# A change to a kernel

A Trainium2 kernel in raw Bass. Each change is traced through the code before it is run; then its result is given, and at the end why.

## The inputs

From the reference program:

~~~python
D_MODEL = 1024
BATCH = 1
SEQ = 256
DEPTH = 2
N_EVEN = (DEPTH + 1) // 2
N_ODD = DEPTH // 2
POOL_DIM = D_MODEL // 2
POOL_WINDOWS = (2, 4, 8, 16)
N_POOL_GROUPS = len(POOL_WINDOWS)
POOL_GROUP_DIM = POOL_DIM // N_POOL_GROUPS
MLA_HEADS = 8
QK_NOPE_DIM = 64
QK_ROPE_DIM = 32
QK_DIM = QK_NOPE_DIM + QK_ROPE_DIM
V_HEAD_DIM = 64
Q_LORA_RANK = 256
KV_LORA_RANK = 128
ROPE_BASE = 10000.0
Q_BLOCK = 128
EVEN_IN_DIM = POOL_DIM + Q_LORA_RANK + KV_LORA_RANK + QK_ROPE_DIM
EVEN_MIX_DIM = POOL_DIM + MLA_HEADS * V_HEAD_DIM
LRU_WIDTH = D_MODEL
LRU_HEADS = 4
LRU_HEAD_DIM = LRU_WIDTH // LRU_HEADS
CONV_WIDTH = 4
LRU_C = 8.0
MEM_TOKENS = 256
MEM_HEADS = 4
MEM_HEAD_DIM = D_MODEL // MEM_HEADS
D_FF = -(-8 * D_MODEL // (3 * 256)) * 256
RMS_EPS = 1e-6
NEG_INF = -1e30
CHUNK = 64
N_MIXERS = 2
N_HEADS = 16
HEAD_DIM = D_MODEL // N_HEADS
IDX_HEADS = 8
IDX_DIM = 64
TOPK_MAX = 256
ROPE_THETA = 10000.0
SSM_GROUP = 16
N_GROUPS = D_MODEL // SSM_GROUP
SSM_STATE = 64
def setup_inputs(seed=0):
    out = dict(first_inputs(seed))
    for name, value in second_inputs(seed + 1).items():
        if name != "x":
            out[name + "_2"] = value
    return out
def setup_inputs(seed=0):
    import zlib
    import numpy as np
    out = dict(_drawn_inputs(seed))
    spreads = {}
    factors = {'ev_norm': 3.595,
     'ev_pool_scale': 3.606,
     'ev_q_norm': 8.0,
     'ev_kv_norm': 7.825,
     'od_norm': 5.236,
     'od_b_rgate': 8.0,
     'od_b_igate': 8.0,
     'xa_norm_x': 8.0,
     'xa_norm_mem': 8.0,
     'ffn_norm': 2.735,
     'norm_mix_2': 5.742,
     'norm_ffn_2': 6.466,
     'attn_q_gain_2': 8.0,
     'attn_k_gain_2': 8.0,
     'ssm_a_re_2': 64.0,
     'ssm_a_im_2': 37.552,
     'ssm_log_dt_2': 45.096,
     'ssm_b_re_2': 48.36,
     'ssm_b_im_2': 49.944,
     'ssm_c_re_2': 49.672,
     'ssm_c_im_2': 54.312,
     'ffn_conv_b_2': 6.893}
    for name, (base, spread) in spreads.items():
        noise = np.random.default_rng([zlib.crc32(name.encode()), seed]).standard_normal(out[name].shape)
        drawn = base * np.exp(spread * noise) if base else spread * noise
        out[name] = __import__('jax').numpy.asarray(drawn.astype(out[name].dtype))
    for name, factor in factors.items():
        out[name] = (out[name] * factor).astype(out[name].dtype)
    return out
~~~

## The kernel

This version passes the check below. Parts that the changes do not touch are left out, as marked.

~~~python
from contextlib import ExitStack
import concourse.bass as bass
import numpy as np
from concourse import mybir
F32 = mybir.dt.float32
I32 = mybir.dt.int32
ALU = mybir.AluOpType
ACT = mybir.ActivationFunctionType
AX = mybir.AxisListType
P = 128
S = 256
D = 1024
KD = D // P
FF = 2816
KF = FF // P
MLA_H, NOPE, ROPE, VH = 8, 64, 32, 64
MEM_H, MEM_D = 4, 256
DSA_H, DSA_D, IDX_H = 16, 64, 8
STATE_TILES = 32
TOPK = 64
RING = 4
SLOT = 1024
EPS = 1e-6
NEG = -1e30
PICKED = -3e38
ROUND = 12582912.0
LOG2E = 1.4426950408889634
LN2_HI, LN2_LO = 0.693359375, -2.12194440e-4
TWO_PI = [6.28125, float(np.float32(2 * np.pi - 6.28125) // 2.0**-21 * 2.0**-21)]
TWO_PI.append(2 * np.pi - TWO_PI[0] - TWO_PI[1])
STAGES = [
    ("ev_in", 8, 8), ("xk0", 8, 8), ("q_up", 2, 8), ("xv0", 4, 2), ("kv_up", 1, 6), ("pool", 1, 4), ("xv0b", 4, 2),
    ("att0", 0, 4),
    ("ev_out", 8, 8), ("xq0", 8, 8), ("att1", 0, 8), ("xo0", 8, 8),
    ("up0", 44, 44), ("down0", 24, 8),
    ("od_xb", 8, 8), ("gates", 4, 16), ("od_gate", 8, 8), ("od_out", 8, 8),
    ("xq1", 8, 8), ("ada_rows0", 0, 1), ("xk1", 8, 8), ("xv1", 4, 2), ("xv1b", 4, 2), ("ada_cols0", 0, 1), ("att2", 0, 8),
    ("xo1", 8, 8),
    ("up1", 44, 44), ("ada_rows1", 0, 1), ("down1", 24, 8), ("ada_cols1", 0, 1),
    ("dki", 1, 1), ("dqi", 4, 4), ("dwi", 0, 1), ("dk", 8, 8), ("dq", 8, 8), ("dv", 4, 2), ("dvb", 4, 2), ("att3", 0, 8),
    ("do", 8, 8),
    ("up2", 44, 44), ("down2", 24, 8),
    ("s5", 0, 8), ("glu", 16, 16),
    ("up3", 44, 44), ("down3", 24, 8),
]
SLOT0, TILE0 = {}, {}
_s = _t = 0
for _name, _n, _m in STAGES:
    SLOT0[_name], TILE0[_name] = _s, _t
    _s, _t = _s + _n, _t + _m
NSLOTS = -(-_s // RING) * RING
COUNT = {name: (n, m) for name, n, m in STAGES}
ADA_TWICE = (3, 5, 8, 12, 15, 18)
ADA_UP0 = (0, 1, 1) + tuple(k for k in range(2, 21) if k not in (9, 17))
ADA_SLOTS = [
    ("ev_out", range(8)), ("xq0", (1, 2, 3, 4, 5, 6, 7, 7)), ("xo0", range(8)),
    ("up0", [2 * k + e for e, k in zip((0, 0, 1) + (0,) * 17, ADA_UP0)]),
    ("od_xb", (0, 1)),
    ("xq1", (0, 1)), ("xk1", range(8)), ("xv1", range(8)), ("xo1", range(0, 8, 2)),
    ("up1", [2 * k + e for k in range(22) for e in range(2 if k in ADA_TWICE else 1)]),
]
ADA_AFTER = [SLOT0[_name] + i for _name, _at in ADA_SLOTS for i in _at]
N_ADA = len(ADA_AFTER)
assert N_ADA == 96 and ADA_AFTER == sorted(ADA_AFTER)
N_WIDE = 44
ADA_HOME = [a % (4 if a < N_WIDE else 2) for a in range(N_ADA)]
ADA_TURN = [ADA_HOME[:a].count(ADA_HOME[a]) + 1 for a in range(N_ADA)]
ADA_FREE = [max((b + 1 for b in range(a) if ADA_HOME[b] == ADA_HOME[a]), default=0) for a in range(N_ADA)]
FAST = [(f"down{i}", 4, 3) for i in range(4)]
CHUNK0, FAST_SLOT = {}, {}
_chunks = 0
for _name, _m, _c in FAST:
    CHUNK0[_name] = _chunks
# ... lines 74 to 86 stand in the diff
PARTS0, _n = {}, 0
for _name in ("q_up", "kv_up", "pool", "gates"):
    PARTS0[_name] = _n
    _n += COUNT[_name][1]
COLS = [
    ("ev_norm", 8), ("pool_scale", 4), ("q_norm", 2), ("kv_norm", 1), ("od_norm", 8), ("conv_w", 32),
    ("conv_b", 8), ("b_r", 8), ("b_i", 8), ("lam", 8), ("xa_x", 16), ("xa_mem", 16), ("ffn_norm", 16),
    ("final_norm", 8), ("c", 8), ("ada_b", 96), ("norm_mix", 16), ("norm_ffn", 16), ("q_gain", 1),
    ("k_gain", 1), ("d_skip", 8), ("fconv_w", 2 * 3 * 44), ("fconv_b", 88), ("w_i", 64),
    ("a_re", 32), ("a_im", 32), ("log_dt", 32),
    ("ident", 128), ("headsum", 128), ("turn", 128), ("tri", 384), ("chunk", 384), ("freq", 2), ("sign", 1),
    ("pool_inv", 64), ("time", 256), ("pick", 63), ("wi_sum", 8),
]
COL0, _n = {}, 0
for _name, _m in COLS:
    COL0[_name] = _n
    _n += _m
NCOLS = _n
FIRST_COLS = 16
CHUNK = 4
CHUNKS = S // CHUNK
S5_ORDER = list(reversed(range(KD)))
EV_ORDER = (7, 5, 3, 1, 6, 4, 2, 0)
HEADS = (MLA_H, MEM_H, MEM_H, DSA_H)
class Attention:
    def __init__(self, n, causal, scale, heads_per_tile, tiles_per_head):
        self.n, self.causal, self.scale = n, causal, scale
        self.heads, self.unit0 = HEADS[n], sum(HEADS[:n])
        self.tile0 = TILE0[f"att{n}"]
        self.heads_per_tile, self.tiles_per_head = heads_per_tile, tiles_per_head
        self.keys = (P, S) if causal else (S, S)
        self.first = (0, self.keys[0])
        self.width = sum(self.keys)
        self.turned_at = {(0, 0): 0, (0, 1): P, (1, 1): S} if causal else \
            {(c, b): c * S + b * P for c in range(2) for b in range(2)}
    def tiles(self, h):
        return [self.tile0 + self.tiles_per_head * h + i for i in range(self.tiles_per_head)]
ATT = [
    Attention(0, True, (NOPE + ROPE) ** -0.5, 2, 1),
    Attention(1, False, MEM_D**-0.5, 1, 2),
    Attention(2, False, MEM_D**-0.5, 1, 2),
    Attention(3, True, DSA_D**-0.5, 2, 1),
]
class Link:
    def __init__(self, eng, sem):
        self.eng, self.sem, self.n = eng, sem, 0
    def __call__(self, ins):
        self.n += 1
        ins.then_inc(self.sem, 1)
        self.eng.wait_ge(self.sem, self.n)
def at(buf, k, n=1, lo=0, hi=P):
    if isinstance(k, int):
        return buf[lo:hi, k * S:(k + n) * S]
    return buf[lo:hi, bass.ds(k * S, n * S)]
def build_program(nc, stream, ada_in, ssm_in, cols_in, x_in, mem_in, pos_in, out):
    with ExitStack() as ctx:
        def sb(name, width, dt=F32):
            return ctx.enter_context(nc.sbuf_tensor(name, [P, width], dt))
        def sem(name):
            return ctx.enter_context(nc.semaphore(name))
        ring = [sb(f"ring{i}", SLOT) for i in range(RING)]
        cols = sb("cols", NCOLS)
        ones = sb("ones", P)
        X = sb("X", KD * S)
# ... lines 151 to 214 left out
        acc_free = sem("acc_free")
# ... lines 216 to 318 left out
        def mid_sum_homes(i, c):
            first = probs if c == 0 else (M, chunk_tab, None, M)[i] if c == 1 else None
            if first is not None:
# ... lines 322 to 338 left out
        def sum_uses(name, n, e):
            return 4 * (CHUNK0[name] + n) + sum_order(n).index(e) + 1
# ... lines 341 to 348 left out
        def _(sp):
# ... lines 350 to 381 left out
            for n, k in enumerate(DOWN_ORDER):
# ... lines 383 to 386 left out
        def _(pe):
# ... lines 388 to 397 left out
            def bank_free(tile):
                pe.wait_ge(acc_free, tile + 1)
            def product(dst, w, src, cols_per=P, first=True, last=True, fresh=None, order=None):
                order = order or range(len(src) - 1, -1, -1)
                for n, (k, r) in enumerate((k, src[k]) for k in order):
                    if fresh is not None and n % 2 == 0:
# ... lines 404 to 407 left out
            def first_tile(name, src, arrived, base):
                w = slot_in(name, 0)
                bank_free(TILE0[name])
# ... lines 411 to 415 left out
            def linear(name, src, fresh=None, first=0, between=None, order=None):
                n = COUNT[name][0]
                for k in range(first, n):
                    w = slot_in(name, k)
                    bank_free(TILE0[name] + k)
                    b = acc[(TILE0[name] + k) % 4]
                    product(b[:, 0:S], w, [at(src, i) for i in range(KD)], fresh=fresh if k == first else None,
                            order=order if k > first else None).then_inc(slot_used, 1)
# ... lines 424 to 440 left out
            def lead(tiles, src, width=S, last=KD - 1, whole=False, second=None):
                before = outs[0]
                outs[0] += 4
                for j, (name, tile) in enumerate(tiles):
                    w = slot_in(name, tile)
                    t = TILE0[name] + tile
                    bank_free(t)
# ... lines 448 to 457 left out
            def late_lead(tiles, src, width=S, whole=False, second=None):
                before = outs[0]
                outs[0] += 4
                for js, rows in ((range(2), DOWN_ORDER[0:6]), (range(2), DOWN_ORDER[6:8]), (range(2, len(tiles)), DOWN_ORDER)):
                    for j in js:
# ... lines 463 to 465 left out
                        bank_free(t)
                        for k in rows:
# ... lines 468 to 470 left out
                            mm = nc.tensor.matmul(acc[t % 4][:, 0:width], w[:, k * P:(k + 1) * P], src(k, width),
                                                  start=k == 0, stop=k == DOWN_ORDER[-1])
                        if rows[-1] == DOWN_ORDER[-1]:
                            mm.then_inc(slot_used, 1)
                        elif j == 1:
                            sums(DOWN_ORDER[-1], whole, second)
                return before
            def value_rows(name, src, n):
                t, k = TILE0[name], n % 8
                if k == 0:
                    bank_free(t + 1)
# ... lines 482 to 517 left out
            def down(name):
                i = int(name[-1])
                for j in range(4):
                    t = TILE0[name] + 2 * j
                    bank_free(t + 1)
# ... lines 523 to 533 left out
                            pe.wait_ge(s5_local, 8)
                        block_product(a[:, 0:P], w[:, 0:h * P], x[0][0], first=first)
                        block_product(a[:, 2 * P:3 * P], w[:, h * P:2 * h * P], x[1][0])
                        if j == 0:
                            pe.wait_ge(mid_sums, 3 * i + c + 1)
                        if c < 2:
                            block_product(b[:, P:2 * P], w2[:, h * P:2 * h * P], d4, first=first).then_inc(slot_used, 2)
                        for e in sum_order(3 * j + c):
                            if c == 2 and e == 0:
                                block_product(b[:, P:2 * P], w2[:, h * P:2 * h * P], d4, first=first).then_inc(slot_used, 2)
                            dst, d = ((b[:, 0:P], d3), (b[:, 2 * P:3 * P], x[0][1]), (a[:, P:2 * P], d2), (corner, x[1][1]))[e]
                            pe.wait_ge(weight_sums, 4 * n + e + 1)
                            block_product(dst, summed_weights(name, 3 * j + c)[e], d, first=first and j == 3 and e == 3,
                                          last=last and e in ((1, 2, 3) if j == 3 else (1, 3))).then_inc(weight_sums_used, 1)
            def ada_rows_of(layer):
                pe.wait_ge(ada_summed, layer + 1)
                t = TILE0[f"ada_rows{layer}"]
                bank_free(t)
                for r in range(12):
                    for e in range(4):
                        n = 12 * e + r
                        mm = nc.tensor.matmul(acc[t % 4][32 * e:32 * e + 32, 0:P], col("pick", 31 - r, 32),
                                              ada_acc[:, n * P:(n + 1) * P], start=r == 0, stop=r == 11)
                mm.then_inc(ada_turn, 1)
            def ada_cols_of(layer):
                pe.wait_ge(ada_rows_out, layer + 1)
                t = TILE0[f"ada_cols{layer}"]
                bank_free(t)
                nc.tensor.transpose(acc[t % 4][:, 0:P], ada_rows[:], ident).then_inc(ada_turn, 1)
            def added_product(dst, w, x, first=False):
                for k in range(len(x)):
                    mm = nc.tensor.matmul(dst, w[:, k * P:(k + 1) * P], x[k], start=first and k == 0, stop=k == len(x) - 1,
                                          skip_group_check=True)
                return mm
            def token_tiles(src, e, half):
                return [src[:, (4 * e + k) * S + half * HALF:(4 * e + k) * S + half * HALF + HALF] for k in range(4)]
            def quick_pair(name, j, src):
                q, t = QUICK_AT[name, j], TILE0[name] + 2 * j
                w, w2 = slot_in(name, 2 * j), slot_in(name, 2 * j + 1)
                bank_free(t + 1)
                a, b = acc[t % 4], acc[(t + 1) % 4]
                chain, side, lower = a[:, P:2 * P], b[:, 0:P], b[:, P:2 * P]
                s1, s2, s3, s4 = quick_weights(q)
                t1, t2, t3, t4 = ([home[:, k * P:(k + 1) * P] for k in range(4)] for home in token_homes)
                added_product(chain, w[:, 0:512], token_tiles(src, 0, 0), first=True).then_inc(pair_steps, 1)
                added_product(side, w[:, 512:1024], token_tiles(src, 1, 0), first=True).then_inc(slot_used, 1)
                if j == QUICK[name][0]:
                    pe.wait_ge(token_sums, list(QUICK).index(name) + 1)
                pe.wait_ge(pair_sums, 4 * q + 2)
                pe.wait_ge(parts_kept, 4 * q + 1)
                added_product(chain, s2, t2).then_inc(pair_steps, 1)
                pe.wait_ge(pair_sums, 4 * q + 3)
                added_product(lower, s3, t3).then_inc(pair_steps, 1)
                pe.wait_ge(parts_kept, 4 * q + 2)
                added_product(chain, s1, t1).then_inc(pair_steps, 1)
                pe.wait_ge(parts_kept, 4 * q + 3)
                added_product(lower, w2[:, 512:1024], t4).then_inc(slot_used, 1)
                pe.wait_ge(pair_sums, 4 * q + 4)
                pe.wait_ge(parts_kept, 4 * q + 4)
                added_product(chain, s4, token_tiles(src, 1, 1)).then_inc(pair_steps, 1)
            def up(name, fresh, between=None):
                for k in range(2, 44):
                    if (name, k // 2) in QUICK_AT:
                        if k % 2 == 0:
# ... lines 598 to 604 stand in the diff
                        between(k)
            def attention(a, q_of, k_of, v_of, tiles_in):
                n = a.heads
                def scores(h):
                    g = a.unit0 + h
                    pe.wait_ge(acc_free, tiles_in(h))
                    if g >= 2:
                        pe.wait_ge(att_masked, g - 1)
                        pe.wait_ge(att_exp, g - 1)
                    for b in range(2):
                        lo, nk = a.first[b], a.keys[b]
                        qs, ks = q_of(h, b), k_of(h, nk)
                        for i, (q, k) in enumerate(zip(qs, ks)):
                            mm = nc.tensor.matmul(score[g % 2][:, lo:lo + nk], q, k, start=i == 0, stop=i == len(qs) - 1)
                    mm.then_inc(att_scores, 1)
                def turn(h):
                    g = a.unit0 + h
                    pe.wait_ge(att_probs, g + 1)
                    if g >= 2:
                        pe.wait_ge(att_copied, g - 1)
                    for (c, b), to in a.turned_at.items():
                        lo = (g % 3) * 2 * S + a.first[b] + c * P
                        mm = nc.tensor.transpose(turned[g % 2][:, to:to + P], probs[:, lo:lo + P], ident)
                    mm.then_inc(att_turned, 1)
                def weigh(h):
                    g = a.unit0 + h
                    pe.wait_ge(att_copied, g + 1)
                    if h == 0:
                        pe.wait_ge(acc_free, 4 + a.tile0)
                    bank_free(a.tiles(h)[-1])
                    for i, t in enumerate(a.tiles(h)):
                        for c in range(2):
                            to = (g % 2) * 2 * S + c * S
                            mm = nc.tensor.matmul(acc[t % 4][:, 0:S], v_of(h, c, i), probs_t[:, to:to + S],
                                                  start=c == 0, stop=c == 1)
                    mm.then_inc(att_pv, 1)
                for s in range(n + 3):
                    if s < n:
                        scores(s)
                    if 2 <= s < n + 2:
                        turn(s - 2)
                    if s >= 3:
                        weigh(s - 3)
            def pair_attention(a, q_of, k_of, v_of, beside, rows):
                pairs = a.heads // 2
                def scores(p):
                    g = a.unit0 + 2 * p
                    if g:
                        pe.wait_ge(att_masked, g)
                    if g and p == 0:
                        pe.wait_ge(att_exp, g)
                    for b in range(2):
                        lo, nk = a.first[b], a.keys[b]
                        for e in range(2):
                            mm = nc.tensor.matmul(score[e][:, lo:lo + nk], q_of(2 * p + e, b), k_of(2 * p + e, nk),
                                                  start=True, stop=True)
                    mm.then_inc(att_scores, 2)
                def turn(h):
                    g = a.unit0 + h
                    pe.wait_ge(att_probs, g + 1)
                    if g >= 2:
                        pe.wait_ge(att_copied, g - 1)
                    for (c, b), to in a.turned_at.items():
                        lo = (g % 4) * a.width + a.first[b] + c * P
# ... lines 669 to 671 left out
                def weigh(p):
# ... lines 673 to 677 left out
                    if p not in (2, 3):
                        bank_free(t)
# ... lines 680 to 730 left out
            linear("ev_in", H, fresh, first=2, between=memory_sums, order=EV_ORDER)
# ... lines 732 to 738 left out
            for s in range(2):
                w = slot_in("q_up", s)
                for e in range(4):
                    t = TILE0["q_up"] + 4 * s + e
                    bank_free(t)
# ... lines 744 to 752 left out
            for p in range(MLA_H // 2):
                t = TILE0["kv_up"] + p
                bank_free(t)
                product(acc[t % 4][:, 0:S], w[:, p * P:(p + 1) * P], [at(H, 2)]).then_inc(part_done, 1)
            for b in range(2):
                t = TILE0["kv_up"] + MLA_H // 2 + b
                bank_free(t)
# ... lines 760 to 764 left out
            for g in range(4):
                t = TILE0["pool"] + g
                bank_free(t)
# ... lines 768 to 780 left out
            up("up0", lead([("up0", 0), ("up0", 1)], gained_in_ffn))
            down("down0")
            linear("od_xb", H, late_lead([("od_xb", k) for k in range(3)], gained_in_y), first=3)
            for hd in range(4):
                w = slot_in("gates", hd)
                for e in range(4):
                    t = TILE0["gates"] + 4 * hd + e
                    bank_free(t)
# ... lines 789 to 798 left out
            down("down1")
            ada_cols_of(1)
            fresh = late_lead([("dki", 0)] + [("dqi", k) for k in range(3)], gained_in_late, S + 1, second=M)
            def project(name, k, fresh=None):
                w = slot_in(name, k)
                t = TILE0[name] + k
                bank_free(t)
# ... lines 806 to 841 left out
            bank_free(t)
# ... lines 843 to 911 left out
            down("down2")
            sums(DOWN_ORDER[-1])
            def local(n):
                i, t = S5_ORDER[n], TILE0["s5"] + n
                pe.wait_ge(s5_shifted, n + 1)
                bank_free(t)
# ... lines 918 to 960 left out
            def gated(k, first, last):
                w = slot_in("glu", k)
                if first == 0:
                    bank_free(TILE0["glu"] + k)
# ... lines 965 to 1003 left out
            up("up3", lead([("up3", 0), ("up3", 1)], gained_in_ffn, S + 1))
            down("down3")
# ... lines 1006 to 1008 left out
        def _(act):
# ... lines 1010 to 1023 left out
            def norm(src, tiles, first=0, after=None, paired=None):
# ... lines 1025 to 1028 left out
                if after:
                    for n_in, k in enumerate(DOWN_ORDER if paired else range(tiles)):
# ... lines 1031 to 1041 left out
            def double_norm():
# ... lines 1043 to 1045 left out
                for n_in, k in enumerate(DOWN_ORDER):
# ... lines 1047 to 1134 left out
            def swiglu(name, i):
# ... lines 1136 to 1149 left out
                for k in range(2, 23 if i == 0 else 0):
                    t = TILE0[name] + 2 * k
                    if k > 2:
                        act.wait_ge(pair_steps, 5 * QUICK_AT[name, k - 1] + 5)
# ... lines 1154 to 1158 left out
                    if k > 2:
                        act.wait_ge(pair_out, QUICK_AT[name, k - 1] + 1)
                        nc.scalar.activation(at(pair, (k - 1) % 2)[:, 0:HALF], quick_out(QUICK_AT[name, k - 1])[:, 0:HALF],
# ... lines 1162 to 1164 left out
            def keep_parts(name, k, which):
                q, t = QUICK_AT[name, k], TILE0[name] + 2 * k
# ... lines 1167 to 1188 left out
            def quick_conv_ffn(name, layer):
                i = layer + 2
                begin(name)
                def first_tap(k):
                    act.wait_ge(ffn_mid, k + (22 * i + 1))
                    if (name, k) in QUICK_AT:
                        act.wait_ge(pair_out, QUICK_AT[name, k] + 1)
                    for e in range(2):
# ... lines 1197 to 1200 left out
                        elif (name, k) in QUICK_AT:
                            src = at(quick_out(QUICK_AT[name, k]), e)
# ... lines 1203 to 1210 left out
                for k in range(1, 24):
                    quick = (name, k) in QUICK_AT
                    if (name, k - 1) in QUICK_AT:
                        q = QUICK_AT[name, k - 1]
# ... lines 1215 to 1302 left out
            swiglu("up0", 0)
# ... lines 1304 to 1451 left out
            quick_conv_ffn("up3", 1)
# ... lines 1453 to 1472 left out
                ins = g.tensor_scalar(whole[:, st * CHUNKS:(st + 1) * CHUNKS], time, turns_lo[:, st:st + 1], None, ALU.mult)
            own(ins)
            for q in quarters:
                own(g.tensor_tensor(r[:, q], r[:, q], whole[:, q], ALU.add))
            for q in quarters:
                own(g.tensor_scalar(r[:, q], r[:, q], 0.5, -0.5, ALU.min, ALU.max))
            pool.sem_inc(s5_angle, 1)
            pool.wait_ge(s5_kernels, 1)
            own(g.memset(V, 0.0))
            own(g.memset(late[:], 0.0))
            pool.sem_inc(s5_cleared, 1)
        @block.vector
        def _(dve):
            v = nc.vector
            own = Link(dve, dve_own)
            norms = [0]
            outs = [0]
            trig = [0]
            adas = [0]
            squares = [0]
            def begin(name):
                dve.wait_ge(acc_free, 4 + TILE0[name])
            def inverse_root(out, by_sqrt=False):
                first = root[:]
                if by_sqrt:
                    first = out
                    own(v.reciprocal(out, root[:]))
                own(v.tensor_tensor(newton[:], first, first, ALU.mult))
                own(v.scalar_tensor_tensor(newton[:], newton[:], -0.5, variance[:], ALU.mult, ALU.mult))
                own(v.scalar_tensor_tensor(out, newton[:], 1.5, first, ALU.add, ALU.mult))
            def inverse_rms(out, features=D, by_sqrt=False):
                n = norms[0]
                norms[0] += 1
                dve.wait_ge(norm_sums, n + 1)
                v.tensor_scalar(variance[:], stat[:, 0:S], 1.0 / features, EPS, ALU.mult, ALU.add)\
                    .then_inc(norm_vars, 1)
                dve.wait_ge(norm_rstd, n + 1)
                inverse_root(out, by_sqrt)
            def scaled(src, tiles, factor, gain, dst, first=0, to=0, shift=None):
                for lo in reversed(range(0, tiles, 2)):
                    m = min(2, tiles - lo)
                    rows = factor.unsqueeze(1).broadcast_to([P, m, S])
                    mid = at(dst, to + lo, m)
                    own(v.tensor_tensor(by_tile(mid), by_tile(at(src, first + lo, m)), rows, ALU.mult))
                    for k in range(lo, lo + m):
                        x, y = mid[:, (k - lo) * S:(k - lo + 1) * S], at(dst, to + k)
                        ins = v.tensor_scalar(y, x, gain(k), shift(k) if shift else None,
                                              ALU.mult, *((ALU.add,) if shift else ()))
                    outs[0] += 1
                    ins.then_inc(norm_out, 1)
                dve.wait_ge(norm_out, outs[0])
            def norm(src, tiles, gain, dst, first=0, to=0, features=D):
                dve.sem_inc(norm_in, 1)
                squares[0] += 1
                inverse_rms(rstd[:], features, True)
                scaled(src, tiles, rstd[:], gain, dst, first, to)
            def whole_sums():
                squares[0] += 1
                dve.wait_ge(norm_squares, squares[0])
                own(v.tensor_tensor(SQ[:, 0:4 * S], SQ[:, 0:4 * S], SQ[:, 4 * S:8 * S], ALU.add))
                own(v.tensor_tensor(SQ[:, 0:2 * S], SQ[:, 0:2 * S], SQ[:, 2 * S:4 * S], ALU.add))
                dve.sem_inc(norm_summed, 1)
            def add_square(n, order):
# ... lines 1536 to 1545 stand in the diff
                    if dst is not gained_in_late:
                        dve.sem_inc(norm_summed, 1)
            def lead_norm(src, factor, shift=None):
                for lo in reversed(range(0, KD, 2)):
                    for k in (lo, lo + 1):
                        ins = v.tensor_tensor(at(H, k), src(k), factor, ALU.mult)
                        if shift:
                            own(ins)
                            ins = v.tensor_scalar(at(H, k), at(H, k), shift(k), None, ALU.add)
                    outs[0] += 1
                    ins.then_inc(norm_out, 1)
            def by_tile(ap):
                return ap.rearrange("p (k t) -> p k t", t=S)
            def residual(name, slots_per_tile=1, gain=None, adas_with=0, next_gain=None, gained_in=None):
                begin(name)
                for k in range(8):
                    dve.wait_ge(slot_used, RING + SLOT0[name] + slots_per_tile + k * slots_per_tile)
                    b = acc[(TILE0[name] + k) % 4][:, 0:S]
                    if gain is None:
                        v.tensor_tensor(at(X, k), b, at(X, k), ALU.add).then_inc(acc_free, 1)
                    else:
                        v.scalar_tensor_tensor(at(X, k), b, gain(k), at(X, k), ALU.mult, ALU.add)\
                            .then_inc(acc_free, 1)
                    dve.wait_ge(acc_free, 4 + TILE0[name] + k + 1)
                    gain_tile(k, next_gain, gained_in)
                    if k < adas_with:
                        ada(1)
                dve.wait_ge(acc_free, 4 + TILE0[name] + 8)
            def sum_weights(name, n):
                d, s = CHUNK0[name] + n, SLOT0[name] + 2 * n
                m = P * DOWN_TILES[n % 3]
                dve.wait_ge(loaded[s % RING], 16 * (s // RING + 1))
                dve.wait_ge(loaded[(s + 1) % RING], 16 * ((s + 1) // RING + 1))
                a11, a12 = (ring[s % RING][:, e * m:(e + 1) * m] for e in range(2))
                a21, a22 = (ring[(s + 1) % RING][:, e * m:(e + 1) * m] for e in range(2))
                s3, s1, s2, s4 = (x[:, 0:m] for x in summed_weights(name, n))
                for e, (dst, x, y, op) in enumerate(((s3, a11, a21, ALU.subtract), (s1, a21, a22, ALU.add),
                                                     (s2, s1, a11, ALU.subtract), (s4, a12, s2, ALU.subtract))):
                    if n < 2 and name in QUICK_LAST:
                        dve.wait_ge(pair_steps, 5 * (QUICK_LAST[name] + n))
                    elif n:
                        dve.wait_ge(weight_sums_used, sum_uses(name, n - (2 if name in QUICK_LAST else 1), e))
                    v.tensor_tensor(dst, x, y, op).then_inc(weight_sums, 1)
                    dve.wait_ge(weight_sums, 4 * d + e + 1)
            def sum_mids(i, c, steps=range(4)):
                (b11, b12), (b21, b22) = mid_blocks(c)
                t2, t3, t4 = (home[:, 0:P * DOWN_TILES[c]].rearrange("p (k t) -> p k t", t=HALF)
                              for home in mid_sum_homes(i, c))
                for step in steps:
                    if step == 0:
                        if i == 1 and c == 1:
                            dve.wait_ge(s5_angle, 1)
                        own(v.tensor_tensor(t3, b22, b12, ALU.subtract))
                    elif step == 1:
                        own(v.tensor_tensor(b12, b12, b11, ALU.subtract))
                    elif step == 2:
                        own(v.tensor_tensor(t2, b22, b12, ALU.subtract))
                    else:
                        own(v.tensor_tensor(t4, b21, t2, ALU.subtract))
                        dve.sem_inc(mid_sums, 1)
            def halves(ap):
                return ap.rearrange("p (q t) -> p q t", t=HALF)
            def twice(ap):
                return ap.unsqueeze(1).broadcast_to([P, 2, HALF])
# ... lines 1610 to 1624 left out
            def update(name, k, c, gain):
                if gain is None:
# ... lines 1627 to 1630 left out
                dve.wait_ge(acc_free, 4 + TILE0[name] + DOWN_ORDER.index(k) + 1)
            def paired_residual(name, gain=None, next_gain=None, gained_in=None):
                begin(name)
                for j in range(4):
                    for c in range(3):
                        n = 3 * j + c + (2 if name in QUICK_LAST else 1)
                        if n < 12:
                            sum_weights(name, n)
                    t = TILE0[name] + 2 * j
                    a, b, home = acc[t % 4][:, :], acc[(t + 1) % 4][:, :], pair_home(int(name[-1]))
                    if j and name != "down3":
                        add_square(2 * j, DOWN_ORDER)
# ... lines 1643 to 1655 left out
                    for n in (2 * j, 2 * j + 1):
                        k = DOWN_ORDER[n]
                        if name != "down3":
                            gain_tile(k, next_gain, gained_in, DOWN_ORDER)
                        if name == "down1" and n >= 2:
                            own(v.tensor_tensor(at(M, 0), at(M, 0), at(M, DOWN_ORDER[n - 1]), ALU.add))
# ... lines 1662 to 1912 left out
            def sum_pair(name, j):
                q, s = QUICK_AT[name, j], SLOT0[name] + 2 * j
# ... lines 1915 to 1925 left out
            def combine_pair(name, j, tiles_apart):
                q, t = QUICK_AT[name, j], TILE0[name] + 2 * j
# ... lines 1928 to 1937 left out
            def quick_swiglu(name, layer):
                def gated_tile(k):
                    dve.wait_ge(silu_done, k + (22 * layer + 1))
                    own(v.tensor_tensor(at(FFN, k), at(pair, k % 2), quick_out(QUICK_AT[name, k])[:, P:3 * P], ALU.mult))
# ... lines 1942 to 1951 left out
                sum_weights(f"down{layer}", 0)
                gated_tile(21)
                sum_weights(f"down{layer}", 1)
            def swiglu(name, layer):
# ... lines 1956 to 1996 left out
                else:
                    sum_weights(f"down{layer}", 0)
# ... lines 1999 to 2003 left out
                paired_residual(f"down{layer}", next_gain=(lambda k: fm_gain[:, k:k + 1]) if layer else (lambda k: col("od_norm", k)),
# ... lines 2005 to 2013 left out
            def conv_ffn(layer, s5=False):
# ... lines 2015 to 2021 left out
                    for e in range(2):
                        c = k + (22 if e == 0 else 0)
                        b = acc[(TILE0[name] + 2 * k + e) % 4]
                        if k == 0:
                            b = at(FFN, 10 + e)
                            shifted_lead_tile(name, e, b, rstd[:])
                            dve.sem_inc(lead_out, 1)
                        z = (2 * (k % 2) + e) * S
                        dve.wait_ge(conv_first, k * 2 + (8 + 44 * layer + e + 1))
                        own(v.scalar_tensor_tensor(pair[:, z + 1:z + S], b[:, 0:S - 1],
                                                   col("fconv_w", c + (3 * layer + 1) * 44),
                                                   pair[:, z + 1:z + S], ALU.mult, ALU.add))
                        own(v.scalar_tensor_tensor(pair[:, z + 2:z + S], b[:, 0:S - 2],
                                                   col("fconv_w", c + 3 * layer * 44),
                                                   pair[:, z + 2:z + S], ALU.mult, ALU.add))
                        dve.sem_inc(acc_free, 1)
                    dve.wait_ge(silu_done, k + (44 + (8 if layer else 0) + 22 * layer + 1))
                    own(v.tensor_tensor(at(FFN, k), at(pair, 2 * (k % 2)), at(pair, 2 * (k % 2) + 1), ALU.mult))
                    dve.sem_inc(ffn_mid, 1)
                    if k in (8, 16):
                        sum_mids(layer + 2, k // 8 - 1)
                sum_weights(f"down{layer + 2}", 0)
                sum_mids(layer + 2, 2)
                paired_residual(f"down{layer + 2}", lambda k: mod_col(layer, 5, k))
                if s5:
                    own(v.memset(probs[:, 0:4 * S].rearrange("p (q c) -> p q c", c=CHUNKS)[:, :, 0:1], 0.0))
                    dve.sem_inc(s5_kernels_out, 1)
            def quick_conv_ffn(layer):
                name, i = f"up{layer + 2}", layer + 2
                inverse_rms(rstd[:])
                lead_norm(gained_in_ffn, rstd[:], lambda k: mod_col(layer, 3, k))
                begin(name)
                def taps(k):
                    for e in range(2):
                        c = k + (22 if e == 0 else 0)
                        quick = (name, k) in QUICK_AT
                        b = at(FFN, 10 + e) if k == 0 else at(quick_out(QUICK_AT[name, k]), e) if quick else \
                            acc[(TILE0[name] + 2 * k + e) % 4]
                        z = (2 * (k % 2) + e) * S
                        dve.wait_ge(conv_first, k * 2 + (8 + 44 * layer + e + 1))
                        own(v.scalar_tensor_tensor(pair[:, z + 1:z + S], b[:, 0:S - 1], col("fconv_w", c + (3 * layer + 1) * 44),
                                                   pair[:, z + 1:z + S], ALU.mult, ALU.add))
                        own(v.scalar_tensor_tensor(pair[:, z + 2:z + S], b[:, 0:S - 2], col("fconv_w", c + 3 * layer * 44),
                                                   pair[:, z + 2:z + S], ALU.mult, ALU.add))
                        if not quick and k:
                            dve.sem_inc(acc_free, 1)
                    dve.sem_inc(taps_out, 1)
                def gated_tile(k):
                    dve.wait_ge(silu_done, k + (44 + 8 + 22 + 1))
                    own(v.tensor_tensor(at(FFN, k), at(pair, 2 * (k % 2)), at(pair, 2 * (k % 2) + 1), ALU.mult))
                    dve.sem_inc(ffn_mid, 1)
                for e in range(2):
                    shifted_lead_tile(name, e, at(FFN, 10 + e), rstd[:])
                    dve.sem_inc(acc_free, 1)
                    dve.sem_inc(lead_out, 1)
                for k in range(1, 22):
                    late_taps = (name, k - 1) in QUICK_AT
                    if not late_taps:
                        taps(k - 1)
                    if k == 1:
                        sum_tokens(H)
                    if k == 2:
                        gated_tile(0)
                    if k < 21 and (name, k + 1) in QUICK_AT:
# ... lines 2086 to 2091 stand in the diff
                        taps(k - 1)
                    if (name, k) in QUICK_AT:
# ... lines 2094 to 2100 stand in the diff
                sum_mids(i, 2)
                paired_residual(f"down{i}", lambda k: mod_col(layer, 5, k))
            def drive_powers(half, j, temps):
                dst = big[:, 2048:10240].rearrange("p (s e j c) -> p s e j c", e=2, j=CHUNK, c=32)
                dst = dst[:, 16 * half:16 * half + 16]
                re, im = (by_state(drive_in[:, e * 1024 + half * 512:e * 1024 + half * 512 + 512]) for e in range(2))
                t0, t1 = by_state(temps[:, 0:512]), by_state(temps[:, 512:1024])
                if j < CHUNK - 1:
                    pr, pi = (x[:, 16 * half:16 * half + 16].unsqueeze(2).broadcast_to([P, 16, 32])
                              for x in pw[CHUNK - 1 - j])
                    own(v.tensor_tensor(t0, re, pr, ALU.mult))
                    own(v.tensor_tensor(t1, im, pi, ALU.mult))
                    own(v.tensor_tensor(dst[:, :, 0, j, :], t0, t1, ALU.add))
                    own(v.tensor_tensor(t0, re, pi, ALU.mult))
                    own(v.tensor_tensor(t1, im, pr, ALU.mult))
                    own(v.tensor_tensor(dst[:, :, 1, j, :], t0, t1, ALU.subtract))
                else:
                    own(v.tensor_copy(dst[:, :, 0, j, :], re))
                    own(v.tensor_scalar(dst[:, :, 1, j, :], im, -1.0, None, ALU.mult))
                dve.sem_inc(s5_padded, 1)
            def output_powers(l, part):
                if l == part == 0:
                    dve.wait_ge(c_in, 16)
                dst = c_pow[part].rearrange("p (s l c) -> p s l c", l=CHUNK, c=32)[:, :, l, :]
                re, im = (by_state(V[:, e * 1024:e * 1024 + 1024]) for e in range(2))
                t0, t1 = by_state(SQ[:, 0:1024]), by_state(SQ[:, 1024:2048])
                pr, pi = (x.unsqueeze(2).broadcast_to([P, 32, 32]) for x in pw[l + 1])
                own(v.tensor_tensor(t0, re, pi if part else pr, ALU.mult))
                own(v.tensor_tensor(t1, im, pr if part else pi, ALU.mult))
                own(v.tensor_tensor(dst, t0, t1, ALU.add if part else ALU.subtract))
                dve.sem_inc(s5_powers, 1)
            def skip_terms(tiles):
                dve.wait_ge(s5_local, 8)
                for i in tiles:
                    k0 = kernels(i, 0)
                    own(v.scalar_tensor_tensor(k0, ident, col("d_skip", i), k0, ALU.mult, ALU.add))
            v.memset(ones[:], 1.0).then_inc(ones_set, 1)
            dve.sem_inc(ffn_mid, 2)
            dve.wait_ge(gains_in, 16)
            dve.sem_inc(norm_in, 1)
            for k in range(KD):
                if k % 2 == 0:
                    dve.wait_ge(x_loaded[k // 2], 16)
                ins = v.tensor_scalar(gained_in_ffn(k), at(X, k), col("ev_norm", k), None, ALU.mult).then_inc(gained, 1)
            whole_sums()
            inverse_rms(rstd[:], by_sqrt=True)
            dve.sem_inc(norm_in, 1)
            lead_norm(gained_in_ffn, rstd[:])
            dve.wait_ge(params_in, 16)
            begin("ev_in")
            for k in range(2):
                lead_tile("ev_in", k, at(Y, k))
            whole_sums()
            inverse_rms(mem_rstd)
            scaled(MEM, KD, mem_rstd, lambda k: col("xa_mem", k), M)
            dve.wait_ge(cond_done, 1)
            dve.wait_ge(pos_loaded, 16)
            own(v.tensor_copy(pos_f, pos_i))
            own(v.tensor_scalar(keep, at(pos_f, 0), 0.0, None, ALU.not_equal))
            own(v.tensor_scalar(restart, at(pos_f, 0), 0.0, None, ALU.is_equal))
            for i in range(2):
                own(v.tensor_scalar(at(late, 4 + i), at(pos_f, i), col("freq", i), None, ALU.mult))
                for e in range(2):
                    wrapped(at(late, 2 * i + e), at(late, 4 + i), at(late, 6), e == 0)
# ... lines 2165 to 2216 left out
            swiglu("up0", 0)
# ... lines 2218 to 2467 left out
def _tiles(w, order=None):
# ... lines 2469 to 2552 left out
~~~

## The check

Each version is built for the chip and then run in the instruction-level simulator with its race detector on. The run must end, and the outputs must be finite and agree with the reference within bounds. A version can fail by a data race, a semaphore race, a deadlock, NaN or inf, wrong values, a read of memory that it has not written, or a refusal by the build. The simulator fills memory that was never written with NaN and refuses most reads of bytes that still belong to an earlier tile.

## Change 1, to the kernel above

~~~diff
--- before.py
+++ after.py
@@ -74,13 +74,13 @@
     for _j in range(_m * _c):
         FAST_SLOT[SLOT0[_name] + 2 * _j] = FAST_SLOT[SLOT0[_name] + 2 * _j + 1] = _chunks + _j
     _chunks += _m * _c
-QUICK = {"up0": range(2, 22), "up3": range(3, 21)}
+QUICK = {"up0": range(2, 22), "up3": [k for k in range(3, 19) if k not in (9, 14)]}
 QUICK_AT, QUICK_SLOT = {}, {}
 for _name, _js in QUICK.items():
     for _j in _js:
         QUICK_SLOT[SLOT0[_name] + 2 * _j] = QUICK_SLOT[SLOT0[_name] + 2 * _j + 1] = QUICK_AT[_name, _j] = len(QUICK_AT)
 HALF = P
-MID_STEPS = {10: ((0, 0), (0, 1)), 12: ((0, 2),), 14: ((0, 3),), 18: ((1, 0), (1, 1)), 20: ((1, 2),), 21: ((1, 3),)}
+MID_STEPS = {11: ((0, 0),), 13: ((0, 1), (0, 2)), 15: ((0, 3),), 18: ((1, 0), (1, 1)), 19: ((1, 2), (1, 3))}
 DOWN_TILES = (4, 4, 3)
 QUICK_LAST = {f"down{n[-1]}": max(q for (m, _), q in QUICK_AT.items() if m == n) for n in QUICK}
 DOWN_ORDER = (0, 1, 2, 3, 4, 5, 7, 6)
@@ -598,7 +598,7 @@
                             quick_pair(name, k // 2, H)
                         continue
                     w = slot_in(name, k)
-                    bank_free(TILE0[name] + k)
+                    bank_free(TILE0[name] + (k | 1 if (name, k // 2 - 2) in QUICK_AT else k))
                     product(acc[(TILE0[name] + k) % 4][:, 0:S], w, [at(H, i) for i in range(KD)],
                             fresh=fresh if k == 2 else None).then_inc(slot_used, 1)
                     if between:
@@ -1536,10 +1536,12 @@
                 dve.wait_ge(norm_squares, squares[0] + n)
                 own(v.tensor_tensor(at(SQ, 0), at(SQ, 0), at(SQ, order[n - 1]), ALU.add))
             def gain_tile(k, gain, dst, order=range(KD)):
+                n = order.index(k)
+                if n >= 2 and order is not DOWN_ORDER and n == KD - 1:
+                    add_square(n, order)
                 if gain:
                     v.tensor_scalar(dst(k), at(X, k), gain(k), None, ALU.mult).then_inc(gained, 1)
-                n = order.index(k)
-                if n >= 2 and (n % 2 or order is not DOWN_ORDER):
+                if n >= 2 and (n % 2 if order is DOWN_ORDER else n < KD - 1):
                     add_square(n, order)
                 if n == KD - 1:
                     squares[0] += KD
@@ -2086,6 +2088,8 @@
                         sum_pair(name, k + 1)
                     if k == 20:
                         sum_weights(f"down{i}", 0)
+                    if k == 21:
+                        sum_weights(f"down{i}", 1)
                     if k > 2:
                         gated_tile(k - 2)
                     if late_taps:
@@ -2094,7 +2098,6 @@
                         combine_pair(name, k, True)
                     for c, step in MID_STEPS.get(k, ()):
                         sum_mids(i, c, (step,))
-                sum_weights(f"down{i}", 1)
                 gated_tile(20)
                 taps(21)
                 gated_tile(21)
~~~

### Trace

1. Hunks in order.
 - `QUICK["up3"]` becomes a list: 3..8, 10..13, 15..18. This touches `QUICK_AT`, `QUICK_SLOT`, `QUICK_LAST`, and through them `pair_steps`, `pair_sums`, `parts_kept`, `pair_out`.
 - `MID_STEPS` moves steps of `sum_mids` to iterations 11, 13, 15, 18 and 19.
 - In `up`, an ordinary tile may wait `bank_free` on `k | 1` (PSUM banks, `acc_free`).
 - `gain_tile`: outside `DOWN_ORDER`, the n=7 `add_square` precedes the gain (`SQ`, `norm_squares`, `gained`).
 - `sum_weights("down3", 1)` moves from behind the loop into iteration 21, ahead of `gated_tile(19)`.

2. Numbering. up0 still takes q=0..19. up3 has 6+4+4=14 pairs, q=20..33: pair 8 is q=25, pair 10 is q=26, pair 13 is q=29, pair 15 is q=30, pair 18 is q=33. `QUICK[name][0]` on the list is 3, so the `token_sums` wait still sits on the first quick pair. `QUICK_LAST["down3"]` is 33, formerly 37; both are odd, so a two-way alternation by q keeps its phase. The body of `summed_weights` is left out.

3. `pair_steps`. `quick_pair` increments it on the first chain, s2, s3, s1 and s4: five per pair, 170 in all. `sum_weights` n=0 waits 5*33=165, through q=32. n=1 waits 5*34=170, through q=33. Both are reachable, and the second is exactly the final total.

4. Bank counts. `begin` waits `4 + TILE0`, so `acc_free` is 4 plus the tiles freed, and `bank_free(t)` waits for tile t-4. With t relative to up3:
 - Tile 18 (pair 9): 18//2-2=7 is quick, so the wait is on tile 19, meaning pair 7 entirely free. Tile 19: `19 | 1` is 19.
 - Tile 28 (pair 14): pair 12 is quick, so all of it must be free.
 - Tile 38 (pair 19) needs pair 17; tile 40 (pair 20) needs pair 18.
 - Tile 42 (pair 21): pair 19 is ordinary, so plain `bank_free(42)` waits for tile 38.
 - Tiles 2 to 5: pairs -1 and 0 are not quick, so nothing changes. In up0 only tiles 2 and 3 are ordinary, also unchanged.
 If a quick pair releases its tiles one after the other, an even tile could otherwise enter on half a release; the new wait covers the whole pair.

5. Could the stricter wait close a cycle? Tile 18 needs pair 7's release. Taking it from `combine_pair(7)`, whose releasing lines are left out, that is vector iteration 7. Up to there the vector stream asks at most `sum_pair(8)`, whose slots follow pair 6's. Nothing there needs pair 9.

6. Order of releases around pair 9, on the vector queue:
 - iteration 8: `sum_pair(9)` skipped, `gated_tile(6)`, `taps(7)`, `combine_pair(8)`;
 - iteration 9: late taps, `sum_pair(10)`, `gated_tile(7)`, `taps(8)`, no combine;
 - iteration 10: `taps(9)` first, two `acc_free` increments, then `sum_pair(11)`, `gated_tile(8)`, `combine_pair(10)`.
 Pair 9's tiles are released after pair 8's and before pair 10's, so the count still names tiles in order. Quick pair 11 waits `bank_free(t + 1)`, requiring pair 9 free: met early in iteration 10, before `combine_pair(11)` needs its products. Pair 14 repeats this at iterations 14 and 15.

7. Does the ACT handshake hold at `taps(9)`? `first_tap(9)` waits `ffn_mid >= 9 + 67 = 76`. The base is 2+66=68, so eight gated tiles, 0..7, are needed; `gated_tile(7)` ran in iteration 9. `gated_tile(8)` in iteration 10 needs silu 8, which needs `taps(8)`, iteration 9. ACT lines 1215 onward are left out. The old schedule already had ordinary to quick at 2/3 and quick to ordinary at 20/21, so both edges are shapes that stream must handle, and the printed tests are membership tests.

8. `sum_pair(10)` stands before `gated_tile(7)` in iteration 9. Its slots 20 and 21 reuse those of pair 8, whose products must have ended for `combine_pair(8)` in iteration 8. No need for `gated_tile(7)` appears there.

9. Output homes. If `quick_out` alternates on q, q=26 (pair 10) overwrites q=24 (pair 7), last read by `taps(7)` in iteration 8. q=27 (pair 11) overwrites q=25 (pair 8), last read in iteration 9. Skipping a pair lengthens the distance. `pair` is indexed by `k % 2`, independent of q.

10. Tail. Iteration 19: `gated_tile(17)`, `taps(18)`. Iteration 20: `taps(19)`, then `sum_weights` 0, which needs down slots 0,1 and so up3 tiles 40,41 consumed. Those need pair 18 released, iteration 18. Iteration 21: `taps(20)`, then `sum_weights` 1, which needs down slots 2,3 and so tiles 42,43 consumed. Do these need anything later on the vector queue? Tiles 42,43 need tiles 38,39 released, done by `taps(19)` in iteration 20. Their operand is `H`, not FFN. No cycle. Then `gated_tile(19)` uses silu 19, after `taps(19)`; behind the loop `gated_tile(20)`, `taps(21)`, `gated_tile(21)` follow as their waits demand: `first_tap(21)` needs tiles through 19.

11. Overwriting by the earlier n=1 sum: the last quick output is read by `taps(18)` in iteration 19, and the last quick weights are protected by the 170 wait. Later n>=2 sums wait `sum_uses(name, n - 2, e)`, unchanged.

12. `MID_STEPS`. Chunk 0 begins at 11; FFN tiles through 9 are gated, and tiles 0..7 suffice. Steps 1 and 2 run in order at 13, step 3 at 15 raises `mid_sums`. Chunk 1 begins at 18 with tiles through 16 gated, covering 8..15; its steps 2 and 3 at 19 follow 0 and 1. Chunk 2 follows `gated_tile(21)`. The in-place b12 update still follows step 0's read. Homes are `probs` and `M`, and neither chunk starts earlier than before (10 and 18).

13. `gain_tile`. For n=2..6 gain then square, as before. For n=7 `add_square(7)` waits for seven squares, tiles 0..6, and reads `SQ` tile 6; tile 6's X and gain were already issued. It cannot demand tile 7's gain. The second condition excludes 7, so no double addition. With `DOWN_ORDER`, n=3,5,7 are unchanged. `squares[0] += KD` still comes after both.

14. The wait removed from behind the last gain: `own(add_square)` used to follow it. Vector readers such as `lead_norm` come after `inverse_rms`, which waits `norm_sums` and links several later vector instructions through `own`. The gain also carries `.then_inc(gained, 1)` for other engines. Program order alone would not suffice, since the Trainium skill's Vector page says the pipeline flush does not make a same-engine read-after-write safe; here semaphore waits and several instructions lie between. The PE-side waits on `gained` are left out.

15. Weighing. No printed line yields a cycle, miscounted wait or stale operand. The riskiest access is an ordinary tile entering banks just held by a quick pair, such as tile 18; `bank_free(TILE0[name] + (k | 1 ...))` closes it. Residual risk lies in the left-out ACT loop around isolated ordinary pairs. The forecast is that the version passes.

Verdict before the run: it passes the check (chance of passing: 80 in 100).

### Result

The version passed the check.

## Why change 1 passed

A near version failed with a semaphore race:

~~~text
SemaphoreRace: PE (I-8296) waits for semaphore $123 acc_free >= 417, which can be met by Activation (I-10464) (incremented it to 417) and also by DVE (I-15880) (incremented it to 418): on hardware the wait may pass after either.
~~~

From that version to this one:

~~~diff
--- before.py
+++ after.py
@@ -599,5 +599,5 @@
                         continue
                     w = slot_in(name, k)
-                    bank_free(TILE0[name] + k)
+                    bank_free(TILE0[name] + (k | 1 if (name, k // 2 - 2) in QUICK_AT else k))
                     product(acc[(TILE0[name] + k) % 4][:, 0:S], w, [at(H, i) for i in range(KD)],
                             fresh=fresh if k == 2 else None).then_inc(slot_used, 1)
~~~

The easiest place to break is `up3`'s tile 40. `TILE0["up3"]` is 376, so plain `bank_free` there waits `acc_free >= 417`, the message's value. Pair 18 is quick, and its two releases bring the count to 417 and 418. The message gives 417 to Activation and 418 to DVE, two queues that nothing orders at this wait. Once the new list makes pair 19 ordinary, PE goes straight from that ordinary pair to tile 40. The differing expression turns 40 into 41, so PE waits for 418, which needs both increments.

Tiles 18, 28 and 38 also take the stricter wait, but each follows a quick pair (8, 13, 18). That pair's handshakes over `parts_kept` probably show PE, before the wait, the release that a plain wait would count. The same handshakes likely protected tile 42 in the kernel before the change, where it followed quick pair 20. The Activation lines are left out, so both points are inferred.

The deciding rule comes from the message: a wait must not be satisfiable by either of two unordered increments. Elsewhere, `sum_weights` for `down3` asks `pair_steps` for 165 and 170, and 34 quick pairs at five each supply 170.

On a chip. No chip run of this version is shown, and a pass in the simulator leaves that open.

The trace in hindsight. The forecast was right. Step 4 decided it: it lists "tile 40 (pair 20) needs pair 18" and says the new wait covers the whole pair. Step 15 chose tile 18 as its example; the message's 417 is 376+40+1, tile 40, the only ordinary tile pair behind an ordinary pair with a quick one two back. Steps 5 and 6 followed releases on the vector queue only, whereas the message shows Activation making one of pair 18's. Steps 5, 7, 9 and 14 leaned on left-out lines, step 9 on an assumed alternation. The pass settles, for the checker, the doubts over the Activation loop, the output homes and the earlier `sum_weights`.

To carry over. When a change alters which tile pairs take a path whose releases come from two engines, find each later wait on the shared count that falls between the two increments, and check that it asks for the second, that the second is ordered after the first or after the wait, or that the waiting engine already knows one of the two before the wait.
